# A change to a kernel

A Trainium2 kernel in raw Bass. Each change is traced through the code before it is run; then its result is given, and at the end why.

## The inputs

From the reference program:

~~~python
D_MODEL = 2048
BATCH = 1
SEQ = 512
DEPTH = 1
A_HEADS = 8
A_HEAD_DIM = 64
A_WIDTH = A_HEADS * 2 * A_HEAD_DIM
B_HEADS = 8
B_HEAD_DIM = 128
B_WIDTH = B_HEADS * B_HEAD_DIM
B_GROUPS = ((128, 1), (512, 4), (2048, 16))
C_WIDTH = 1024
C_CONV = 3
N_BRANCH = 3
Q_BLOCK = 128
N_ALIBI = A_HEADS + len(B_GROUPS) * B_HEADS
RMS_EPS = 1e-6
SPLIT_SIZES = ([A_WIDTH] * 4
               + [B_WIDTH] * (3 * len(B_GROUPS))
               + [B_WIDTH]
               + [C_WIDTH] * 4
               + [N_BRANCH * D_MODEL])
N_IN = int(sum(SPLIT_SIZES))
SPLIT_POINTS = [int(v) for v in np.cumsum(SPLIT_SIZES)[:-1]]
kernel_name = "hybrid_diffattn_dilated_shortconv_gated_merge"
_drawn_inputs = setup_inputs
def setup_inputs(seed: int = 0) -> dict:
    key = jax.random.key(seed)
    ks = jax.random.split(key, 16)
    f32 = jnp.float32
    nrm = lambda k, shape, s: (jax.random.normal(k, shape, f32) * s).astype(f32)
    return {
        "x": nrm(ks[0], (BATCH, SEQ, D_MODEL), 1.0),
        "norm_g": 1.0 + nrm(ks[1], (DEPTH, D_MODEL), 0.02),
        "w_in": nrm(ks[2], (DEPTH, D_MODEL, N_IN), D_MODEL ** -0.5),
        "gate_b": nrm(ks[3], (DEPTH, N_BRANCH * D_MODEL), 0.02),
        "lambda_q1": nrm(ks[4], (DEPTH, A_HEAD_DIM), 0.1),
        "lambda_k1": nrm(ks[5], (DEPTH, A_HEAD_DIM), 0.1),
        "lambda_q2": nrm(ks[6], (DEPTH, A_HEAD_DIM), 0.1),
        "lambda_k2": nrm(ks[7], (DEPTH, A_HEAD_DIM), 0.1),
        "subln_g": 1.0 + nrm(ks[8], (DEPTH, 2 * A_HEAD_DIM), 0.02),
        "conv_w": nrm(ks[9], (DEPTH, C_CONV, C_WIDTH), C_CONV ** -0.5),
        "w_branch_a": nrm(ks[10], (DEPTH, A_WIDTH, D_MODEL), A_WIDTH ** -0.5),
        "w_branch_b": nrm(ks[11], (DEPTH, B_WIDTH, D_MODEL), B_WIDTH ** -0.5),
        "w_branch_c": nrm(ks[12], (DEPTH, C_WIDTH, D_MODEL), C_WIDTH ** -0.5),
        "w_out": nrm(ks[13], (DEPTH, D_MODEL, D_MODEL), D_MODEL ** -0.5),
        "final_g": 1.0 + nrm(ks[14], (D_MODEL,), 0.02),
    }
def setup_inputs(seed=0):
    import zlib
    import numpy as np
    out = dict(_drawn_inputs(seed))
    spreads = {}
    factors = {'norm_g': 3.526,
     'gate_b': 8.0,
     'lambda_q1': 2.884,
     'lambda_k1': 7.938,
     'lambda_q2': 8.0,
     'lambda_k2': 3.275,
     'subln_g': 8.0,
     'final_g': 2.784}
    for name, (base, spread) in spreads.items():
        noise = np.random.default_rng([zlib.crc32(name.encode()), seed]).standard_normal(out[name].shape)
        drawn = base * np.exp(spread * noise) if base else spread * noise
        out[name] = __import__('jax').numpy.asarray(drawn.astype(out[name].dtype))
    for name, factor in factors.items():
        out[name] = (out[name] * factor).astype(out[name].dtype)
    return out
~~~

## The kernel

This version passes the check below. Parts that the changes do not touch are left out, as marked.

~~~python
import math
from contextlib import ExitStack
import concourse.bass as bass
from concourse import mybir
P = 128
D = 2048
T = 512
KT = D // P
HEADS = 8
HU = 8 * P
RING = 3
NBLK1, NBLK2, NBLK3 = 18, 6, 16
NHU1, NHU2 = 36, 9
W1 = HEADS * NHU1
W2 = KT * NHU2
W3 = 2 * NBLK3
LAM_INIT = 0.8 - 0.6 * math.exp(-0.3 * 0)
EPS = 1e-6
FAR = 1e30
SCALE_A = 64 ** -0.5
SCALE_B = 128 ** -0.5
C_MA, C_M0, C_M12, C_ID, C_ONE, C_SL = 0, 512, 512 + 515, 1283, 1283 + 128, 1283 + 256
C_END = C_SL + 4 * HEADS
S_G, S_GB, S_SUB, S_CONV, S_FG = 0, 16, 64, 65, 89
S_END = 105
Y_ITEMS = [2, 2, 2, 1, 2, 1, 1, 1, 0]
M_ITEMS = [0, 0, 0, 0, 2, 2, 2, 2, 0]
N_Y, N_M = 12, 8
AQ, AK, AV, AZ, Q0, K0, Q1, K1, Q2, K2, V0, V1, V2, BZ, CB, CC, CX, CZ = range(NBLK1)
def first_merged_ring():
    ticks, y = [], 0
    for t in range(NHU2):
        items = [("y", y + m) for m in range(Y_ITEMS[t])]
        y += Y_ITEMS[t]
        ticks.append(items + [("w", W1 + RING + t)])
    return ticks
def last_merged_ring():
    ticks, m = [], 0
    for t in range(NHU2):
        ticks.append([("w", W1 + (KT - 1) * NHU2 + RING + t)] + [("m", m + x) for x in range(M_ITEMS[t])])
        m += M_ITEMS[t]
    return ticks
R_FIRST = W1 + RING
R_LAST = W1 + N_Y + (KT - 1) * NHU2 + RING
PLACE = {x: R_FIRST + n for n, x in enumerate(x for tick in first_merged_ring() for x in tick)}
PLACE |= {x: R_LAST + n for n, x in enumerate(x for tick in last_merged_ring() for x in tick)}
R_OUT = R_LAST + NHU2 + N_M
SPLIT = [AQ, AK, Q0, K0]
STAGED = SPLIT + [AV, V0, V1, V2]
TURN_P, TURN_V = [5, 8, 11, 14], [7, 10, 13]
TURN_SPLIT = [0, 1, 2, 3, 4, 5, 7, 8, 11, 14]
SPLIT_AT = (0, 8, 10)
FIRST_UNITS = [(0, 0), (1, 0), (0, 1), (1, 1)]
X_LOADS = [(0, 1), (1, 1)] + [(k, 2) for k in range(2, KT, 2)]
SQ_VECTOR, SQ_SCALAR = [9, 10], list(range(11, KT))
SQ_POOL = [k for k in range(KT) if k not in SQ_VECTOR + SQ_SCALAR]
X_ADDS = len(SQ_VECTOR + SQ_SCALAR)
BY_POOL = [3, 7, 11, 15]
BY_VECTOR = [k for k in range(KT) if k not in BY_POOL]
def program(nc, wst, x_t, cols_d, lam_d, const_d, out_d):
    f32, f32r = mybir.dt.float32, mybir.dt.float32r
    ALU, ACT, AX = mybir.AluOpType, mybir.ActivationFunctionType, mybir.AxisListType
    y_dram = nc.dram_tensor("y_dram", (3 * HEADS, P, T), f32, kind="Internal").ap()
    m_dram = nc.dram_tensor("m_dram", (KT, P, T), f32, kind="Internal").ap()
    with ExitStack() as ctx:
        def sb_in(c):
            return lambda name, shape, dt=f32: c.enter_context(nc.sbuf_tensor(name, shape, dt))
        def sem(name):
            return ctx.enter_context(nc.semaphore(name))
        sb = sb_in(ctx)
        act_hi, act_lo = sb("act_hi", [P, KT, T], f32r), sb("act_lo", [P, KT, T], f32r)
        raw = [sb(f"raw{i}", [P, HU]) for i in range(RING)]
        w_hi = [sb(f"w_hi{i}", [P, HU], f32r) for i in range(RING)]
        w_lo = [sb(f"w_lo{i}", [P, HU], f32r) for i in range(RING)]
        rstd = sb("rstd", [P, T])
        cols = sb("cols", [P, S_END])
        eps = sb("eps", [P, 1])
        lam_col = sb("lam_col", [P, 1])
        gsub = sb("gsub", [P, 1])
        ones = sb("ones", [P, P])
        ident = sb("ident", [P, P])
        with ExitStack() as c1:
            s1 = sb_in(c1)
            masks = s1("masks", [P, C_ID])
            slopes = s1("slopes", [P, 4 * HEADS])
            slope = s1("slope", [P, 4])
            taps = s1("taps", [P, 3])
            lam_in = s1("lam_in", [1, 4 * 64])
            lam_w = s1("lam_w", [1, 2 * 64])
            lam_s = s1("lam_s", [1, 8])
            nmax, sums, rsum = s1("nmax", [P, 2]), s1("sums", [P, 2]), s1("rsum", [P, 2])
            small_words = C_ID + 4 * HEADS + 7 + 6 * 64 + 8 + 6 + 64
            stage = [s1(f"stage{n}", [P, T]) for n in range(2)]
            z = s1("z", [P, T])
            cb, cc, cx = s1("cb", [P, T]), s1("cc", [P, T]), s1("cx", [P, T])
            blk = {b: stage[b % 2] for b in STAGED} | {AZ: z, BZ: z, CZ: z, CB: cb, CC: cc, CX: cx}
            for b in (Q1, K1, Q2, K2):
                blk[b] = s1(f"qk{b}", [P, T])
            qk_hi = {b: s1(f"qk_hi{b}", [P, T], f32r) for b in SPLIT}
            qk_lo = {b: s1(f"qk_lo{b}", [P, T], f32r) for b in SPLIT}
            v_hi, v_lo = s1("v_hi", [P, 4, P], f32r), s1("v_lo", [P, 4, P], f32r)
            v_g = {g: s1(f"v_g{g}", [P, 4, P]) for g in (1, 2)}
            pt_hi, pt_lo = s1("pt_hi", [P, 16 * P], f32r), s1("pt_lo", [P, 16 * P], f32r)
            pt_g = s1("pt_g", [P, 2, 4, P])
            sq_hi, sq_lo = s1("sq_hi", [P, T], f32r), s1("sq_lo", [P, T], f32r)
            ones_r = s1("ones_r", [P, P], f32r)
            th, tmp_a, o_a = s1("th", [P, T]), s1("tmp_a", [P, T]), s1("o_a", [P, T])
            sq_a, inv_a = th, tmp_a
            sc, pr = s1("sc", [P, 2 * T]), s1("pr", [P, 6 * P])
            y_a, y_b = s1("y_a", [P, T]), s1("y_b", [P, T])
            y_c = y_b
            u = s1("u", [P, T + 2])
            sc_a = sc[:, :].rearrange("p (m q) -> p m q", m=2)
            pt_a = [t[:, :].rearrange("p (n q) -> p n q", n=4) for t in (pt_hi, pt_lo)]
            pt_b = [t[:, :].rearrange("p (n c b) -> p n c b", n=4, c=4) for t in (pt_hi, pt_lo)]
        with ExitStack() as c0:
            s0 = sb_in(c0)
            s0("below", [P, small_words])
            x_raw = s0("x_raw", [P, KT, T])
            xacc, xacc_pool = s0("xacc", [P, T]), s0("xacc_pool", [P, T])
        with ExitStack() as c2:
            s2 = sb_in(c2)
            gate = [s2(f"gate{b}", [P, T]) for b in range(3)]
            merged = s2("merged", [P, T])
            y_hi, y_lo = s2("y_hi", [P, 3 * HEADS, T], f32r), s2("y_lo", [P, 3 * HEADS, T], f32r)
        with ExitStack() as c3:
            s3 = sb_in(c3)
            s3("kept", [P, 4 * T])
            res = s3("res", [P, KT, T])
            rsq = [s3(f"rsq{i}", [P, T]) for i in range(RING)]
            racc = s3("racc", [P, T])
            frstd = s3("frstd", [P, T])
            fcol = s3("fcol", [P, 4])
        pb = [ctx.enter_context(nc.psum_tensor(f"proj{i}", [P, T], f32)) for i in range(RING)]
        sc_ps = [ctx.enter_context(nc.psum_tensor(f"sc_ps{i}", [P, T], f32)) for i in range(2)]
        tr_ps = [ctx.enter_context(nc.psum_tensor(f"tr_ps{i}", [P, T], f32)) for i in range(2)]
        o_ps = ctx.enter_context(nc.psum_tensor("o_ps", [P, T], f32))
        cols_in, lam_ones_in, const_in = sem("cols_in"), sem("lam_ones_in"), sem("const_in")
        x_in = [sem(f"x_in{i}") for i in range(len(X_LOADS))]
        res_in = sem("res_in")
        raw_in = [sem(f"raw_in{i}") for i in range(RING)]
        y_stored = [sem(f"y_stored{b}") for b in range(3)]
        m_stored = sem("m_stored")
        out_stored = sem("out_stored")
        hi_done, lo_done, pe_used = sem("hi_done"), sem("lo_done"), sem("pe_used")
        evac_done = sem("evac_done")
        xh_done, xl_done = sem("xh_done"), sem("xl_done")
        xsq_done, xacc_add, ss_done, std_done = sem("xsq_done"), sem("xacc_add"), sem("ss_done"), sem("std_done")
        pool_sq, pool_add = sem("pool_sq"), sem("pool_add")
        sq_split = sem("sq_split")
        qh_done, ql_done, t_hi = sem("qh_done"), sem("ql_done"), sem("t_hi")
        m15_hi, m15_lo = sem("m15_hi"), sem("m15_lo")
        lam_sum, lam_exp, lam_set, lam_bc = sem("lam_sum"), sem("lam_exp"), sem("lam_set"), sem("lam_bc")
        s_ready, s_free = sem("s_ready"), sem("s_free")
        t_ready, t_free = sem("t_ready"), sem("t_free")
        o_ready, o_free = sem("o_ready"), sem("o_free")
        biased, exp_done, p_ready = sem("biased"), sem("exp_done"), sem("p_ready")
        th_ready, sq_ready, sd_ready, y_ready = sem("th_ready"), sem("sq_ready"), sem("sd_ready"), sem("y_ready")
        gate_done, m_ready = sem("gate_done"), sem("m_ready")
        rsq_done, racc_done, rg_done = sem("rsq_done"), sem("racc_done"), sem("rg_done")
        fcol_done, frstd_ps, frstd_done, fin_ready = sem("fcol_done"), sem("frstd_ps"), sem("frstd_done"), sem("fin_ready")
        fin_pool = sem("fin_pool")
        dve_step = sem("dve_step")
        block = ctx.enter_context(nc.Block())
        def natural(ap):
            return ap
        def by_class(ap):
            return ap.rearrange("p (b c) -> p c b", c=4)
        def as_class(ap):
            return ap.rearrange("p (c b) -> p c b", c=4)
        @block.sync
        def _(sp):
            def load_w(slot, n):
                src = wst[n, :, :] if isinstance(n, int) else wst[bass.ds(n, 1), :, :].rearrange("o p f -> p (o f)")
                sp.dma_start(raw[slot][:, :], src).then_inc(raw_in[slot], 16)
            def load_pair(slot, dram, item):
                sp.dma_start(raw[slot][:, :].rearrange("p (t q) -> p t q", t=2),
                             dram[2 * item:2 * item + 2, :, :].rearrange("t p q -> p t q")).then_inc(raw_in[slot], 16)
            sp.dma_start(cols[:, :], cols_d).then_inc(cols_in, 16)
            for g, (k, n) in enumerate(X_LOADS):
                if k in SPLIT_AT:
                    load_w(SPLIT_AT.index(k), SPLIT_AT.index(k))
                sp.dma_start(x_raw[:, k:k + n, :], x_t[k:k + n, :, :].rearrange("k p t -> p k t")).then_inc(x_in[g], 16)
            sp.dma_start(masks[:, :], const_d[:, 0:C_ID]).then_inc(const_in, 16)
            sp.dma_start(ident[:, :], const_d[:, C_ID:C_ID + P]).then_inc(const_in, 16)
            sp.dma_start(slopes[:, :], const_d[:, C_SL:C_END]).then_inc(const_in, 16)
            with sp.Fori(1, W1 // RING + 1) as i:
                for s in range(RING):
                    sp.wait_ge(lo_done, RING * i + s - RING + 1)
                    load_w(s, RING * i + s)
            for b in range(2):
                sp.wait_ge(y_stored[b], 16 * (HEADS + 1))
            r = W1 + RING
            for kind, n in [x for tick in first_merged_ring() for x in tick]:
                sp.wait_ge(lo_done, r - RING + 1)
                if kind == "y":
                    if n == N_Y - 1:
                        sp.wait_ge(y_stored[2], 16 * (HEADS + 1))
                    load_pair(r % RING, y_dram, n)
                else:
                    load_w(r % RING, n)
                r += 1
            n0 = W1 + NHU2 + RING
            with sp.Fori(0, (KT - 2) * NHU2 // RING) as i:
                for s in range(RING):
                    sp.wait_ge(lo_done, RING * i + (r + s - RING + 1))
                    load_w((r + s) % RING, RING * i + (n0 + s))
            r += (KT - 2) * NHU2
            for kind, n in [x for tick in last_merged_ring() for x in tick]:
                sp.wait_ge(lo_done, r - RING + 1)
                if kind == "m" and n < N_M - 1:
                    sp.wait_ge(m_stored, 16 * (2 * n + 3))
                    load_pair(r % RING, m_dram, n)
                elif kind == "m":
                    sp.wait_ge(m_stored, 16 * KT)
                    sp.dma_start(raw[r % RING][:, 0:T], m_dram[KT - 2, :, :]).then_inc(raw_in[r % RING], 16)
                else:
                    load_w(r % RING, n)
                r += 1
            n0 = W1 + W2 + RING
            left = W3 - RING
            with sp.Fori(0, left // RING) as i:
                for s in range(RING):
                    sp.wait_ge(lo_done, RING * i + (r + s - RING + 1))
                    load_w((r + s) % RING, RING * i + (n0 + s))
            for s in range(left - left % RING, left):
                sp.wait_ge(lo_done, r + s - RING + 1)
                load_w((r + s) % RING, n0 + s)
            for n, k in enumerate(BY_POOL):
                sp.wait_ge(fin_pool, n + 1)
                sp.dma_start(out_d[k, :, :], res[:, k, :]).then_inc(out_stored, 16)
            sp.wait_ge(out_stored, 16 * KT)
        @block.gpsimd
        def _(pool):
            for n, k in enumerate(SQ_POOL):
                pool.wait_ge(xl_done, k + 1)
                dst = xacc_pool[:, :] if n == 0 else x_raw[:, k, :]
                nc.gpsimd.tensor_tensor(dst, x_raw[:, k, :], x_raw[:, k, :], ALU.mult).then_inc(pool_sq, 1)
                if n:
                    pool.wait_ge(pool_sq, n + 1)
                    if n > 1:
                        pool.wait_ge(pool_add, n - 1)
                    nc.gpsimd.tensor_tensor(xacc_pool[:, :], xacc_pool[:, :], x_raw[:, k, :], ALU.add).then_inc(pool_add, 1)
            pool.wait_ge(rsq_done, 1)
            nc.gpsimd.tensor_copy(racc[:, :], rsq[0][:, :]).then_inc(racc_done, 1)
            def add_squares(m, s):
                pool.wait_ge(rsq_done, 3 * m + (2 + s))
                pool.wait_ge(racc_done, 3 * m + (1 + s))
                nc.gpsimd.tensor_tensor(racc[:, :], racc[:, :], rsq[(1 + s) % RING][:, :], ALU.add).then_inc(racc_done, 1)
            with pool.Fori(0, 4) as m:
                for s in range(3):
                    add_squares(m, s)
            for s in range(2):
                add_squares(4, s)
            pool.wait_ge(frstd_done, 1)
            for k in BY_POOL:
                nc.gpsimd.tensor_tensor(res[:, k, :], res[:, k, :], frstd[:, :], ALU.mult).then_inc(fin_pool, 1)
        @block.tensor
        def _(pe):
            pe.sem_inc(pe_used, RING)
            def three(out, w_h, w_l, a_h, a_l, first, last):
                nc.tensor.matmul(out, w_h, a_h, start=first, stop=False)
                nc.tensor.matmul(out, w_h, a_l, start=False, stop=False)
                return nc.tensor.matmul(out, w_l, a_h, start=False, stop=last)
            def multiply(bank, slot, m_hi, m_lo, k0, first, last, fresh=False):
                for k in range(8):
                    if fresh:
                        pe.wait_ge(xl_done, k0 + k + 1)
                    ws = slice(k * P, (k + 1) * P)
                    end = three(pb[bank][:, :], w_hi[slot][:, ws], w_lo[slot][:, ws], m_hi[:, k0 + k, :],
                                m_lo[:, k0 + k, :], first and k == 0, last and k == 7)
                end.then_inc(pe_used, 1)
            def scaled(i, b):
                pe.wait_ge(evac_done, NBLK1 * i + (RING + b + 1))
            def split_ready(i, b):
                pe.wait_ge(ql_done, len(SPLIT) * i + (SPLIT.index(b) + 1))
            def scores_a(i, q):
                n = P * (q + 1)
                split_ready(i, AK)
                pe.wait_ge(s_free, 9 * i + (q + 1))
                for step, (q_part, k_part) in enumerate(((qk_hi, qk_hi), (qk_hi, qk_lo), (qk_lo, qk_hi))):
                    for m in range(2):
                        rows, qs = slice(64 * m, 64 * m + 64), slice(P * q, P * q + P)
                        end = nc.tensor.matmul(sc_ps[m][:, 0:n], q_part[AQ][rows, qs], k_part[AK][rows, 0:n],
                                               start=step == 0, stop=step == 2)
                end.then_inc(s_ready, 1)
            def turn(i, idx, tiles):
                pe.wait_ge(t_free, 16 * i + (idx + 1))
                for n, tile in enumerate(tiles):
                    end = nc.tensor.transpose(tr_ps[idx % 2][:, n * P:(n + 1) * P], tile, ident[:, :])
                end.then_inc(t_ready, 1)
            def probs_a(i, q):
                pe.wait_ge(p_ready, 8 * i + (q + 1))
                turn(i, 1 + q, [pr[:, n * P:(n + 1) * P] for n in range(q + 1)])
            def values_a(i):
                pe.wait_ge(t_free, 16 * i + (2 + 5))
                pe.wait_ge(o_free, 2 * i + 1)
                for n in range(4):
                    end = three(o_ps[:, n * P:T], v_hi[:, n, :], v_lo[:, n, :], pt_a[0][:, n, n * P:T],
                                pt_a[1][:, n, n * P:T], n == 0, n == 3)
                end.then_inc(o_ready, 1)
            def squares_a(i):
                pe.wait_ge(sq_split, i + 1)
                pe.wait_ge(s_free, 9 * i + 5)
                nc.tensor.matmul(sc_ps[0][:, :], ones_r[:, :], sq_hi[:, :], start=True, stop=False)
                nc.tensor.matmul(sc_ps[0][:, :], ones_r[:, :], sq_lo[:, :], start=False, stop=True).then_inc(s_ready, 1)
            def scores_b(i, c):
                scaled(i, K2)
                pe.wait_ge(s_free, 9 * i + (6 + c))
                qs = slice(c * P, (c + 1) * P)
                for g, (q, k) in enumerate(((Q0, K0), (Q1, K1), (Q2, K2))):
                    if g == 0:
                        three(sc_ps[0][:, :], qk_hi[q][:, qs], qk_lo[q][:, qs], qk_hi[k][:, :], qk_lo[k][:, :], True, True)
                    else:
                        end = nc.tensor.matmul(sc_ps[1][:, (g - 1) * P:g * P], blk[q][:, qs], blk[k][:, qs],
                                               start=True, stop=True)
                end.then_inc(s_ready, 1)
            def probs_b(i, c):
                pe.wait_ge(p_ready, 8 * i + (5 + c))
                turn(i, TURN_P[c], [pr[:, n * P:(n + 1) * P] for n in range(4)])
                turn(i, TURN_P[c] + 1, [pr[:, n * P:(n + 1) * P] for n in range(4, 6)])
            def values_b(i):
                pe.wait_ge(t_free, 16 * i + (2 + 16))
                pe.wait_ge(o_free, 2 * i + 2)
                for g in (1, 2):
                    for c in range(4):
                        nc.tensor.matmul(o_ps[:, c * P:(c + 1) * P], v_g[g][:, c, :], pt_g[:, g - 1, c, :],
                                         start=g == 1 and c == 0, stop=False)
                for n in range(4):
                    bs = slice(32 * n, min(32 * n + 64, P))
                    end = three(as_class(o_ps[:, :])[:, :, bs], v_hi[:, n, :], v_lo[:, n, :], pt_b[0][:, n, :, bs],
                                pt_b[1][:, n, :, bs], False, n == 3)
                end.then_inc(o_ready, 1)
            def quarter(tile):
                return [tile[:, n * P:(n + 1) * P] for n in range(4)]
            def first_blocks():
                for n, (w, half) in enumerate(FIRST_UNITS):
                    pe.wait_ge(evac_done, w + 1)
                    pe.wait_ge(lo_done, n + 1)
                    multiply(w, n % RING, act_hi, act_lo, 8 * half, half == 0, half == 1, fresh=w == 0)
                pe.wait_ge(lam_ones_in, 16 * 2)
                pe.wait_ge(xacc_add, X_ADDS)
                nc.tensor.matmul(o_ps[:, :], ones[:, :], xacc[:, :], start=True, stop=True).then_inc(ss_done, 1)
                pe.wait_ge(lam_set, 1)
                pe.wait_ge(const_in, 16 * 3)
                nc.tensor.matmul(tr_ps[0][:, 0:1], ones[0:1, :], lam_s[0:1, 4:5], start=True,
                                 stop=True).then_inc(lam_bc, 1)
# ... lines 348 to 381 left out
            blocks(0, 2)
            with pe.Fori(1, HEADS) as i:
                blocks(i, 0)
            def merge_block(evac, ready, y_needed=(0, 0, 0)):
                for b in range(3):
                    pe.wait_ge(evac_done, evac + (b + 1))
                    for half in range(2):
                        pe.wait_ge(lo_done, ready[2 * b + half])
                        multiply(b, (2 * b + half) % RING, act_hi, act_lo, 8 * half, half == 0, half == 1)
                for b in range(3):
                    pe.wait_ge(evac_done, evac + (b + 4))
                    pe.wait_ge(lo_done, ready[6 + b])
                    if y_needed[b]:
                        pe.wait_ge(lo_done, y_needed[b])
                    multiply(b, (6 + b) % RING, y_hi, y_lo, 8 * b, True, True)
            evac0 = NBLK1 * HEADS
            merge_block(evac0, [W1 + t + 1 if t < RING else PLACE["w", W1 + t] + 1 for t in range(NHU2)],
                        [PLACE["y", 4 * b + 3] + 1 for b in range(3)])
            with pe.Fori(1, KT - 1) as j:
                merge_block(NBLK2 * j + evac0, [NHU2 * j + (W1 + N_Y + t + 1) for t in range(NHU2)])
            n_last = W1 + (KT - 1) * NHU2
            merge_block(NBLK2 * (KT - 1) + evac0,
                        [n_last + N_Y + t + 1 if t < RING else PLACE["w", n_last + t] + 1 for t in range(NHU2)])
            evac0 += NBLK2 * KT
            n0 = W1 + W2
            def out_block(bank, slot, evac, ready):
                pe.wait_ge(evac_done, evac + 1)
                for half in range(2):
                    for sem_, value in ready[half]:
                        pe.wait_ge(sem_, value)
                    multiply(bank, (slot + half) % RING, act_hi, act_lo, 8 * half, half == 0, half == 1)
            out_block(0, 0, evac0, [[(lo_done, PLACE["w", n0] + 1), (lo_done, PLACE["m", 3] + 1)],
                                    [(lo_done, PLACE["w", n0 + 1] + 1), (lo_done, PLACE["m", 7] + 1), (m15_lo, 1)]])
            def out_round(m):
                for s in range(3):
                    at = [R_OUT + 2 * s + half for half in range(2)]
                    ready = [[(lo_done, 6 * m + x)] for x in at]
                    out_block((1 + s) % RING, (2 + 2 * s) % RING, 3 * m + (evac0 + 1 + s), ready)
# ... lines 420 to 436 left out
        def _(act):
# ... lines 438 to 440 left out
            for b in range(3):
                act.sem_inc(y_stored[b], 16)
            act.sem_inc(m_stored, 16)
            def split_hi(slot_raw, slot_w, used, loads):
                act.wait_ge(raw_in[slot_raw], 16 * loads)
                act.wait_ge(pe_used, used)
                nc.scalar.activation(w_hi[slot_w][:, :], raw[slot_raw][:, :], ACT.Copy).then_inc(hi_done, 1)
            def split_hi_pair(slot_raw, dst, item, loads):
                act.wait_ge(raw_in[slot_raw], 16 * loads)
                nc.scalar.activation(dst[:, 2 * item:2 * item + 2, :].rearrange("p t q -> p (t q)"),
                                     raw[slot_raw][:, :], ACT.Copy).then_inc(hi_done, 1)
            def split_1(i, t):
                split_hi(t % RING, t % RING, NHU1 * i + (t + RING + 1), (NHU1 // RING) * i + (t // RING + 2))
            def square_x(k):
                act.wait_ge(xl_done, k + 1)
                nc.scalar.activation(x_raw[:, k, :], x_raw[:, k, :], ACT.Square).then_inc(xsq_done, 1)
# ... lines 457 to 469 left out
            def root_of_mean():
                act.wait_ge(ss_done, 1)
                nc.scalar.activation(rstd[:, :], o_ps[:, :], ACT.Sqrt, scale=1.0 / D, bias=eps[:, :]).then_inc(std_done, 1)
            def exps(i, idx, tile, spans, scale):
                act.wait_ge(biased, 8 * i + (idx + 1))
                for m, (lo, hi) in enumerate(spans):
                    end = nc.scalar.activation(tile[:, lo:hi], tile[:, lo:hi], ACT.Exp, scale=scale,
                                               bias=nmax[:, m:m + 1], accum_out=sums[:, m:m + 1])
                end.then_inc(exp_done, 1)
            def turned(i, idx, dst, n):
                assert idx in TURN_SPLIT
                act.wait_ge(t_ready, 16 * i + (idx + 1))
                nc.scalar.activation(dst, tr_ps[idx % 2][:, 0:n * P].rearrange("p (n q) -> p n q", n=n),
                                     ACT.Copy).then_inc(t_hi, 1)
            def split_block(i, w):
                act.wait_ge(evac_done, NBLK1 * i + (RING + w + 1))
                nc.scalar.activation(qk_hi[w][:, :], blk[w][:, :], ACT.Copy).then_inc(qh_done, 1)
            def tanh_half(i, w):
                act.wait_ge(evac_done, NBLK1 * i + (RING + w + 1))
                nc.scalar.activation(th[:, :], blk[w][:, :], ACT.Tanh, scale=0.5).then_inc(th_ready, 1)
            def store_y(i, b, tile):
                act.dma_start(y_dram[bass.ds(i + HEADS * b, 1), :, :].rearrange("o p q -> p (o q)"), tile[:, :]).then_inc(y_stored[b], 16)
            def head(i):
                fresh = isinstance(i, int)
                for w in range(NBLK1):
# ... lines 495 to 528 left out
                    if w == 9:
                        act.wait_ge(y_ready, 2 * i + 1)
                        store_y(i, 0, y_a)
                    if w == 15:
                        act.wait_ge(o_free, 2 * i + 3)
                        store_y(i, 1, y_b)
                    if w == CZ:
                        act.wait_ge(y_ready, 2 * i + 2)
                        store_y(i, 2, y_c)
            head(0)
            with act.Fori(1, HEADS) as i:
                head(i)
            def tanh_gate(done, b, col):
                act.wait_ge(evac_done, done)
                nc.scalar.activation(gate[b][:, :], gate[b][:, :], ACT.Tanh, scale=0.5, bias=col).then_inc(gate_done, 1)
            evac0 = NBLK1 * HEADS + RING
            r = W1 + RING
            for t, tick in enumerate(first_merged_ring()):
# ... lines 547 to 587 left out
            def split_3(m, t):
                a, b = r + 2 + t, n + 2 + t
                split_hi(a % RING, b % RING, 6 * m + (b + 1), 2 * m + (a // RING + 1))
            def square_out(evac, k, s, rounds):
                if isinstance(k, int):
                    x_k, g_k = res[:, k, :], cols[:, S_FG + k:S_FG + k + 1]
                else:
                    x_k = res[:, bass.ds(k, 1), :].rearrange("p o q -> p (o q)")
                    g_k = cols[:, bass.ds(k + S_FG, 1)]
                if rounds is not None:
                    act.wait_ge(racc_done, rounds)
                act.wait_ge(evac_done, evac)
                nc.scalar.activation(rsq[s][:, :], x_k, ACT.Square).then_inc(rsq_done, 1)
                act.wait_ge(rsq_done, k + 1)
                nc.scalar.activation(x_k, x_k, ACT.Copy, scale=g_k).then_inc(rg_done, 1)
            evac1 = NBLK1 * HEADS + NBLK2 * KT + RING
            for t in range(2):
                a, b = r + t, n + t
                split_hi(a % RING, b % RING, b + 1, a // RING + 1)
            square_out(evac1 + 1, 0, 0, None)
            def out_round(m, splits):
                for s in range(3):
                    for half in range(2):
                        if 2 * s + half < splits:
                            split_3(m, 2 * s + half)
                    k = 3 * m + (1 + s)
                    square_out(3 * m + (evac1 + 2 + s), k, (1 + s) % RING,
                               None if isinstance(m, int) and k < RING else 3 * m + (s - 1))
# ... lines 616 to 627 left out
        def _(dve):
            steps = {"base": 0, "n": 0, "i": 0, "per": 0}
            def link(ins):
                steps["n"] += 1
                ins.then_inc(dve_step, 1)
                done = steps["base"] + steps["n"]
                dve.wait_ge(dve_step, steps["per"] * steps["i"] + done if steps["per"] else done)
            def enter(i, per):
                steps.update(i=i, per=per, base=steps["base"] + steps["n"], n=0)
            def leave(count):
                assert steps["n"] == steps["per"], steps
                steps.update(base=steps["base"] + steps["per"] * count, n=0, i=0, per=0)
# ... lines 640 to 645 left out
            def split_lo(slot_raw, slot_w, hi):
                dve.wait_ge(hi_done, hi)
                tt(w_lo[slot_w][:, :], raw[slot_raw][:, :], w_hi[slot_w][:, :].bitcast(f32), ALU.subtract).then_inc(lo_done, 1)
            def split_lo_pair(slot_raw, lo, hi_part, item, hi):
                dve.wait_ge(hi_done, hi)
                tt(lo[:, 2 * item:2 * item + 2, :].rearrange("p t q -> p (t q)"), raw[slot_raw][:, :],
                   hi_part[:, 2 * item:2 * item + 2, :].rearrange("p t q -> p (t q)").bitcast(f32), ALU.subtract).then_inc(lo_done, 1)
            def split_1(i, t):
                split_lo(t % RING, t % RING, NHU1 * i + (t + RING + 1))
            def x_low(k):
                dve.wait_ge(xh_done, k + 1)
                stt(act_lo[:, k, :], x_raw[:, k, :], cols[:, S_G + k:S_G + k + 1], act_hi[:, k, :].bitcast(f32),
                    ALU.mult, ALU.subtract).then_inc(xl_done, 1)
            def add_squares_x(k):
                n = (SQ_VECTOR + SQ_SCALAR).index(k)
                if k in SQ_VECTOR:
                    link(tt(xacc[:, :] if n == 0 else x_raw[:, k, :], x_raw[:, k, :], x_raw[:, k, :], ALU.mult))
                else:
                    dve.wait_ge(xsq_done, SQ_SCALAR.index(k) + 1)
                if n > 1:
                    dve.wait_ge(xacc_add, n - 1)
                if n:
                    tt(xacc[:, :], xacc[:, :], x_raw[:, k, :], ALU.add).then_inc(xacc_add, 1)
# ... lines 669 to 684 left out
                    ts(lam_s[:, 4:5], lam_s[:, 6:7], LAM_INIT, None, ALU.add).then_inc(lam_set, 1)
            split_1(0, 0)
            for k in SQ_VECTOR + SQ_SCALAR:
                add_squares_x(k)
            dve.wait_ge(xacc_add, X_ADDS - 1)
            dve.wait_ge(pool_add, len(SQ_POOL) - 1)
            tt(xacc[:, :], xacc[:, :], xacc_pool[:, :], ALU.add).then_inc(xacc_add, 1)
            def reciprocal_root():
                dve.wait_ge(std_done, 1)
                nc.vector.memset(u[:, 0:2], 0.0)
                nc.vector.tensor_copy(ones_r[:, :], ones[:, :])
                link(nc.vector.reciprocal(rstd[:, :], rstd[:, :]))
                dve.wait_ge(lam_bc, 1)
                nc.vector.tensor_copy(lam_col[:, :], tr_ps[0][:, 0:1])
            classed = {Q0, Q1, K1, Q2, K2, V1, V2}
            def scale_block(i, w):
                late = isinstance(i, int) and w == 0
                dve.wait_ge(pe_used, NHU1 * i + (2 * w + 2 + late + RING))
                if w in classed:
                    ins = tt(as_class(blk[w][:, :]), by_class(pb[w % RING][:, :]), by_class(rstd[:, :]), ALU.mult)
                else:
                    ins = tt(blk[w][:, :], pb[w % RING][:, :], rstd[:, :], ALU.mult)
                ins.then_inc(evac_done, 1)
            def bias_a(i, q):
                n = P * (q + 1)
                dve.wait_ge(s_ready, 9 * i + (q + 1))
                if q:
                    dve.wait_ge(p_ready, 8 * i + q)
                for m in range(2):
                    end = stt(sc_a[:, m, 0:n], masks[:, C_MA + T - n:C_MA + T], slope[:, 0:1], sc_ps[m][:, 0:n], ALU.mult, ALU.add)
                end.then_inc(s_free, 1)
                dve.wait_ge(s_free, 9 * i + (q + 2))
                link(nc.vector.reduce_max(rsum[:, :], sc_a[:, :, 0:n], AX.X))
                ts(nmax[:, :], rsum[:, :], -SCALE_A, None, ALU.mult).then_inc(biased, 1)
            def norm_a(i, q):
                n = P * (q + 1)
                dve.wait_ge(exp_done, 8 * i + (q + 1))
                link(nc.vector.reciprocal(rsum[:, :], sums[:, :]))
                link(tt(rsum[:, 1:2], rsum[:, 1:2], lam_col[:, :], ALU.mult))
                link(ts(tmp_a[:, 0:n], sc_a[:, 1, 0:n], rsum[:, 1:2], None, ALU.mult))
                stt(pr[:, 0:n], sc_a[:, 0, 0:n], rsum[:, 0:1], tmp_a[:, 0:n], ALU.mult, ALU.subtract).then_inc(p_ready, 1)
            def bias_b(i, c):
                dve.wait_ge(s_ready, 9 * i + (6 + c))
                if c:
                    dve.wait_ge(p_ready, 8 * i + (4 + c))
                m0 = C_M0 + 3 - c
                stt(sc[:, 0:T], masks[:, m0:m0 + T], slope[:, 1:2], sc_ps[0][:, :], ALU.mult, ALU.add)
                for g in (1, 2):
                    end = stt(sc[:, (3 + g) * P:(4 + g) * P], masks[:, C_M12 + (g - 1) * P:C_M12 + g * P],
                              slope[:, 1 + g:2 + g], sc_ps[1][:, (g - 1) * P:g * P], ALU.mult, ALU.add)
                end.then_inc(s_free, 1)
                dve.wait_ge(s_free, 9 * i + (7 + c))
                link(nc.vector.reduce_max(rsum[:, 0:1], sc[:, 0:6 * P], AX.X))
                ts(nmax[:, 0:1], rsum[:, 0:1], -SCALE_B, None, ALU.mult).then_inc(biased, 1)
            def norm_b(i, c):
                dve.wait_ge(exp_done, 8 * i + (5 + c))
                link(nc.vector.reciprocal(rsum[:, 0:1], sums[:, 0:1]))
                ts(pr[:, :], sc[:, 0:6 * P], rsum[:, 0:1], None, ALU.mult).then_inc(p_ready, 1)
            def turned(i, idx, hi_part, dst, n):
                dve.wait_ge(t_hi, len(TURN_SPLIT) * i + (TURN_SPLIT.index(idx) + 1))
                tt(dst, tr_ps[idx % 2][:, 0:n * P].rearrange("p (n q) -> p n q", n=n), hi_part.bitcast(f32),
                   ALU.subtract).then_inc(t_free, 1)
            def turned_whole(i, idx, dst, n):
                dve.wait_ge(t_ready, 16 * i + (idx + 1))
                nc.vector.tensor_copy(dst, tr_ps[idx % 2][:, 0:n * P].rearrange("p (n q) -> p n q", n=n)).then_inc(t_free, 1)
            def split_block(i, w):
                dve.wait_ge(qh_done, len(SPLIT) * i + (SPLIT.index(w) + 1))
                tt(qk_lo[w][:, :], blk[w][:, :], qk_hi[w][:, :].bitcast(f32), ALU.subtract).then_inc(ql_done, 1)
            def silu(i, idx, w):
                dve.wait_ge(th_ready, 3 * i + (idx + 1))
                link(stt(blk[w][:, :], th[:, :], 1.0, blk[w][:, :], ALU.add, ALU.mult))
            def head(i):
                fresh = isinstance(i, int)
                link(nc.vector.tensor_copy(slope[:, :], slopes[:, bass.ds(4 * i, 4)]))
                link(nc.vector.tensor_copy(taps[:, :], cols[:, bass.ds(3 * i + S_CONV, 3)]))
                for w in range(NBLK1):
                    if 3 <= w < 7:
                        norm_a(i, w - 3)
                    if 11 <= w < 15:
                        norm_b(i, w - 11)
                    if not (fresh and w < 2):
                        split_1(i, 2 * w)
                    if fresh and w == 0:
                        split_1(i, 1)
                        split_1(i, 2)
                        reciprocal_root()
                    if w == 4:
                        silu(i, 0, AZ)
                    if w == 12:
                        turned(i, TURN_V[0], v_hi[:, :, :], v_lo[:, :, :], 4)
                    if w in (13, 14):
                        turned_whole(i, TURN_V[w - 12], v_g[w - 12][:, :, :], 4)
                    if w == 14:
                        silu(i, 1, BZ)
                    if w == 9:
                        dve.wait_ge(sd_ready, i + 1)
                        link(nc.vector.reciprocal(inv_a[:, :], inv_a[:, :]))
                        link(stt(o_a[:, :], o_a[:, :], gsub[:, :], inv_a[:, :], ALU.mult, ALU.mult))
                        dve.wait_ge(y_stored[0], 16 * i + 16)
                        stt(y_a[:, :], o_a[:, :], 0.5, blk[AZ][:, :], ALU.mult, ALU.mult).then_inc(y_ready, 1)
                    scale_block(i, w)
                    if not (fresh and w == 0):
                        split_1(i, 2 * w + 1)
                    if w in SPLIT:
                        split_block(i, w)
                    if 2 <= w < 6:
                        bias_a(i, w - 2)
                    if 10 <= w < 14:
                        bias_b(i, w - 10)
                    if w == 3:
                        turned(i, 0, v_hi[:, :, :], v_lo[:, :, :], 4)
                    if 3 <= w < 7:
                        q = w - 3
                        turned(i, 1 + q, *[t[:, 0:q + 1, q * P:(q + 1) * P] for t in pt_a], q + 1)
                    if 11 <= w < 15:
                        c = w - 11
                        turned(i, TURN_P[c], *[t[:, :, c, :] for t in pt_b], 4)
                        turned_whole(i, TURN_P[c] + 1, pt_g[:, :, c, :], 2)
                    if w == 7:
                        dve.wait_ge(o_ready, 2 * i + 1)
                        nc.vector.tensor_copy(o_a[:, :], o_ps[:, :]).then_inc(o_free, 1)
                        dve.wait_ge(sq_ready, i + 1)
                        tt(sq_lo[:, :], sq_a[:, :], sq_hi[:, :].bitcast(f32), ALU.subtract).then_inc(sq_split, 1)
                    if w == 8:
                        dve.wait_ge(s_ready, 9 * i + 5)
                        ts(sq_a[:, :], sc_ps[0][:, :], 1.0 / P, EPS, ALU.mult, ALU.add).then_inc(s_free, 1)
                    if w == 15:
                        dve.wait_ge(o_ready, 2 * i + 2)
                        dve.wait_ge(y_stored[1], 16 * i + 16)
                        dve.wait_ge(y_stored[2], 16 * i + 16)
                        stt(y_b[:, :].rearrange("p (b c) -> p b c", c=4), o_ps[:, :].rearrange("p (c b) -> p b c", c=4), 0.5,
                            blk[BZ][:, :].rearrange("p (b c) -> p b c", c=4), ALU.mult, ALU.mult).then_inc(o_free, 1)
                    if w == CX:
                        dve.wait_ge(evac_done, NBLK1 * i + (RING + CX + 1))
                        link(tt(u[:, 2:T + 2], blk[CC][:, :], blk[CX][:, :], ALU.mult))
                        link(ts(blk[CC][:, :], u[:, 2:T + 2], taps[:, 2:3], None, ALU.mult))
                        link(stt(blk[CC][:, :], u[:, 1:T + 1], taps[:, 1:2], blk[CC][:, :], ALU.mult, ALU.add))
                        link(stt(blk[CC][:, :], u[:, 0:T], taps[:, 0:1], blk[CC][:, :], ALU.mult, ALU.add))
                        link(tt(blk[CC][:, :], blk[CC][:, :], blk[CB][:, :], ALU.mult))
                    if w == CZ:
                        silu(i, 2, CZ)
                        dve.wait_ge(y_stored[2], 16 * i + 16)
                        dve.wait_ge(y_stored[1], 16 * i + 32)
                        stt(y_c[:, :], blk[CC][:, :], 0.5, blk[CZ][:, :], ALU.mult, ALU.mult).then_inc(y_ready, 1)
            dve.wait_ge(const_in, 16 * 3)
            before = steps["n"]
            head(0)
            links = steps["n"] - before - 1
            with dve.Fori(1, HEADS) as i:
                enter(i - 1, links)
                head(i)
                leave(HEADS - 1)
            def merge(j, t, used, gates):
                if t in (1, 3, 5):
                    b = t // 2
                    dve.wait_ge(pe_used, used)
                    tt(gate[b][:, :], pb[b][:, :], rstd[:, :], ALU.mult).then_inc(evac_done, 1)
                if t >= 6:
                    b = t - 6
                    dve.wait_ge(pe_used, used)
                    dve.wait_ge(gate_done, gates)
                    stt(gate[b][:, :], gate[b][:, :], 1.0, pb[b][:, :], ALU.add, ALU.mult).then_inc(evac_done, 1)
                    if b == 1:
                        dve.wait_ge(evac_done, NBLK2 * j + (NBLK1 * HEADS + RING + 5))
                        link(tt(gate[0][:, :], gate[0][:, :], gate[1][:, :], ALU.add))
                    if b == 2:
                        dve.wait_ge(evac_done, NBLK2 * j + (NBLK1 * HEADS + RING + 6))
                        dve.wait_ge(m_stored, 16 * j + 16)
                        tt(merged[:, :], gate[0][:, :], gate[2][:, :], ALU.add).then_inc(m_ready, 1)
            n_last = W1 + (KT - 1) * NHU2
            for b in range(3):
                dve.wait_ge(y_stored[b], 16 * (HEADS + 1))
            r = W1 + RING
            for t, tick in enumerate(first_merged_ring()):
                for kind, n in tick:
                    if kind == "y":
                        split_lo_pair(r % RING, y_lo, y_hi, n, r + 1)
                    else:
                        split_lo(r % RING, n % RING, r + 1)
                    r += 1
                merge(0, t, W1 + RING + t + 1, 3)
            with dve.Fori(1, KT - 1) as j:
                enter(j - 1, 1)
                for t in range(NHU2):
                    split_lo(t % RING, t % RING, NHU2 * j + (W1 + N_Y + RING + t + 1))
                    merge(j, t, NHU2 * j + (W1 + RING + t + 1), 3 * j + 3)
                leave(KT - 2)
            r = R_LAST
            for t, tick in enumerate(last_merged_ring()):
                for kind, n in tick:
                    if kind == "w":
                        split_lo(r % RING, n % RING, r + 1)
                    elif n < N_M - 1:
                        split_lo_pair(r % RING, act_lo, act_hi, n, r + 1)
                    else:
                        dve.wait_ge(hi_done, r + 1)
                        tt(act_lo[:, KT - 2, :], raw[r % RING][:, 0:T], act_hi[:, KT - 2, :].bitcast(f32),
                           ALU.subtract).then_inc(lo_done, 1)
                    r += 1
                merge(KT - 1, t, n_last + RING + t + 1, 3 * KT)
            dve.wait_ge(m15_hi, 1)
            tt(act_lo[:, KT - 1, :], merged[:, :], act_hi[:, KT - 1, :].bitcast(f32), ALU.subtract).then_inc(m15_lo, 1)
            r, n = R_OUT, W1 + W2 + RING
            def add_residual(used, bank, blk_i):
                dve.wait_ge(pe_used, used)
                x_i = res[:, blk_i, :] if isinstance(blk_i, int) else res[:, bass.ds(blk_i, 1), :].rearrange("p o q -> p (o q)")
                stt(x_i, pb[bank][:, :], 0.5, x_i, ALU.mult, ALU.add).then_inc(evac_done, 1)
            for t in range(2):
                split_lo((r + t) % RING, (n + t) % RING, r + t + 1)
            dve.wait_ge(res_in, 16)
            add_residual(n + 2, 0, 0)
            def out_round(m, splits):
                for s in range(3):
                    for half in range(2):
                        t = 2 * s + half
                        if t < splits:
                            split_lo((r + 2 + t) % RING, (n + 2 + t) % RING, 6 * m + (r + 2 + t + 1))
                    add_residual(6 * m + (n + 2 + 2 * s + 2), (1 + s) % RING, 3 * m + (1 + s))
            with dve.Fori(0, 4) as m:
                out_round(m, 6)
            out_round(4, 3)
            dve.wait_ge(std_done, 2)
            nc.vector.reciprocal(fcol[:, :], fcol[:, :]).then_inc(fcol_done, 1)
            dve.wait_ge(frstd_done, 1)
            for k in BY_VECTOR:
                tt(res[:, k, :], res[:, k, :], frstd[:, :], ALU.mult).then_inc(fin_ready, 1)
def kernel(**inputs):
    import numpy as np
    import concourse.bacc as bacc
    from concourse.bass_utils import run_bass_kernel_spmd
    def get(name):
        return np.ascontiguousarray(inputs[name])
    const = np.zeros((P, C_END), np.float32)
    p = np.arange(P)[:, None]
    dist = p + (T - P) - np.arange(T)[None, :]
    const[:, C_MA:C_MA + T] = np.where(dist >= 0, dist, FAR)
    dist = 4 * p + 3 - np.arange(515)[None, :]
    const[:, C_M0:C_M0 + 515] = np.where((dist >= 0) & (dist <= 128), dist, FAR)
    dist = 4 * (p - np.arange(P)[None, :])
    const[:, C_M12:C_M12 + P] = np.where(dist >= 0, dist, FAR)
    const[:, C_M12 + P:C_M12 + 2 * P] = np.where((dist >= 0) & (dist % 16 == 0), dist, FAR)
    const[:, C_ID:C_ID + P] = np.eye(P)
    const[:, C_ONE:C_ONE + P] = 1.0
    slopes = 2.0 ** (-8.0 * np.arange(1, 4 * HEADS + 1) / (4 * HEADS))
    for h in range(HEADS):
        const[:, C_SL + 4 * h] = -slopes[h] / SCALE_A
        for g in range(3):
            const[:, C_SL + 4 * h + 1 + g] = -slopes[HEADS + g * HEADS + h] / SCALE_B
    def units(w, half):
        return w[half * 8 * P:(half + 1) * 8 * P].reshape(8, P, -1, P).transpose(2, 1, 0, 3).reshape(-1, P, HU)
    w_in = get("w_in")[0]
    wi = [units(w_in, half) for half in range(2)]
    wb = [units(get(f"w_branch_{x}")[0], 0) for x in "abc"]
    wo = [units(get("w_out")[0], half) for half in range(2)]
    nb = HEADS
    order = [0, nb, 2 * nb, 3 * nb]
    b0 = 4 * nb
    order += [b0, b0 + nb, b0 + 3 * nb, b0 + 4 * nb, b0 + 6 * nb, b0 + 7 * nb]
    order += [b0 + 2 * nb, b0 + 5 * nb, b0 + 8 * nb, b0 + 9 * nb]
    c0 = b0 + 10 * nb
    order += [c0, c0 + nb, c0 + 2 * nb, c0 + 3 * nb]
    g0 = c0 + 4 * nb
    wst = np.empty((W1 + W2 + W3, P, HU), np.float32)
    n = 0
    for h in range(HEADS):
        for b in order:
            for half in range(2):
                wst[n] = wi[half][b + h]
                n += 1
    for n_first, (w, half) in enumerate(FIRST_UNITS):
        wst[n_first] = wi[half][order[w]]
    for j in range(KT):
        for b in range(3):
            for half in range(2):
                wst[n] = wi[half][g0 + b * KT + j]
                n += 1
        for b in range(3):
            wst[n] = wb[b][j]
            n += 1
    for j in range(NBLK3):
        for half in range(2):
            wst[n] = wo[half][j]
            n += 1
    x_t = np.ascontiguousarray(get("x")[0].T).reshape(KT, P, T)
    cols = np.concatenate([
        get("norm_g")[0].reshape(KT, P).T,
        get("gate_b")[0].reshape(3, KT, P).transpose(2, 1, 0).reshape(P, 48),
        get("subln_g")[0].reshape(P, 1),
        get("conv_w")[0].reshape(3, HEADS, P).transpose(2, 1, 0).reshape(P, 24),
        get("final_g").reshape(KT, P).T], axis=1)
    lam = np.stack([get(f"lambda_{x}")[0] for x in ("q1", "k1", "q2", "k2")]).reshape(1, 256)
    arrays = {"wst": wst, "x_t": x_t, "cols_d": np.ascontiguousarray(cols), "lam_d": lam, "const_d": const}
    nc = bacc.Bacc("TRN2", target_bir_lowering=False, num_devices=1)
    args = [nc.dram_tensor(k, a.shape, mybir.dt.from_np(a.dtype), kind="ExternalInput").ap() for k, a in arrays.items()]
    args.append(nc.dram_tensor("out_0", (KT, P, T), mybir.dt.float32, kind="ExternalOutput").ap())
    program(nc, *args)
    r = run_bass_kernel_spmd(nc, [arrays], core_ids=[0])
    return r.results[0]["out_0"].reshape(D, T).T.reshape(1, T, D)
~~~

## The check

Each version is built for the chip and then run in the instruction-level simulator with its race detector on. The run must end, and the outputs must be finite and agree with the reference within bounds. A version can fail by a data race, a semaphore race, a deadlock, NaN or inf, wrong values, a read of memory that it has not written, or a refusal by the build. The simulator fills memory that was never written with NaN and refuses most reads of bytes that still belong to an earlier tile.

## Change 1, to the kernel above

~~~diff
--- before.py
+++ after.py
@@ -23,8 +23,8 @@
 C_END = C_SL + 4 * HEADS
 S_G, S_GB, S_SUB, S_CONV, S_FG = 0, 16, 64, 65, 89
 S_END = 105
-Y_ITEMS = [2, 2, 2, 1, 2, 1, 1, 1, 0]
-M_ITEMS = [0, 0, 0, 0, 2, 2, 2, 2, 0]
+Y_ITEMS = [1, 2, 2, 2, 2, 2, 1, 0, 0]
+M_ITEMS = [0, 0, 0, 0, 1, 2, 2, 2, 1]
 N_Y, N_M = 12, 8
 AQ, AK, AV, AZ, Q0, K0, Q1, K1, Q2, K2, V0, V1, V2, BZ, CB, CC, CX, CZ = range(NBLK1)
 def first_merged_ring():
@@ -90,6 +90,8 @@
             lam_s = s1("lam_s", [1, 8])
             nmax, sums, rsum = s1("nmax", [P, 2]), s1("sums", [P, 2]), s1("rsum", [P, 2])
             small_words = C_ID + 4 * HEADS + 7 + 6 * 64 + 8 + 6 + 64
+            y_b, y_a = s1("y_b", [P, T]), s1("y_a", [P, T])
+            y_c = y_b
             stage = [s1(f"stage{n}", [P, T]) for n in range(2)]
             z = s1("z", [P, T])
             cb, cc, cx = s1("cb", [P, T]), s1("cc", [P, T]), s1("cx", [P, T])
@@ -107,8 +109,6 @@
             th, tmp_a, o_a = s1("th", [P, T]), s1("tmp_a", [P, T]), s1("o_a", [P, T])
             sq_a, inv_a = th, tmp_a
             sc, pr = s1("sc", [P, 2 * T]), s1("pr", [P, 6 * P])
-            y_a, y_b = s1("y_a", [P, T]), s1("y_b", [P, T])
-            y_c = y_b
             u = s1("u", [P, T + 2])
             sc_a = sc[:, :].rearrange("p (m q) -> p m q", m=2)
             pt_a = [t[:, :].rearrange("p (n q) -> p n q", n=4) for t in (pt_hi, pt_lo)]
@@ -852,8 +852,6 @@
                         dve.wait_ge(m_stored, 16 * j + 16)
                         tt(merged[:, :], gate[0][:, :], gate[2][:, :], ALU.add).then_inc(m_ready, 1)
             n_last = W1 + (KT - 1) * NHU2
-            for b in range(3):
-                dve.wait_ge(y_stored[b], 16 * (HEADS + 1))
             r = W1 + RING
             for t, tick in enumerate(first_merged_ring()):
                 for kind, n in tick:
@@ -862,6 +860,9 @@
                     else:
                         split_lo(r % RING, n % RING, r + 1)
                     r += 1
+                if t == 1:
+                    for b in range(3):
+                        dve.wait_ge(y_stored[b], 16 * (HEADS + 1))
                 merge(0, t, W1 + RING + t + 1, 3)
             with dve.Fori(1, KT - 1) as j:
                 enter(j - 1, 1)
@@ -871,6 +872,8 @@
                 leave(KT - 2)
             r = R_LAST
             for t, tick in enumerate(last_merged_ring()):
+                if t >= 6:
+                    merge(KT - 1, t, n_last + RING + t + 1, 3 * KT)
                 for kind, n in tick:
                     if kind == "w":
                         split_lo(r % RING, n % RING, r + 1)
@@ -881,7 +884,8 @@
                         tt(act_lo[:, KT - 2, :], raw[r % RING][:, 0:T], act_hi[:, KT - 2, :].bitcast(f32),
                            ALU.subtract).then_inc(lo_done, 1)
                     r += 1
-                merge(KT - 1, t, n_last + RING + t + 1, 3 * KT)
+                if t < 6:
+                    merge(KT - 1, t, n_last + RING + t + 1, 3 * KT)
             dve.wait_ge(m15_hi, 1)
             tt(act_lo[:, KT - 1, :], merged[:, :], act_hi[:, KT - 1, :].bitcast(f32), ALU.subtract).then_inc(m15_lo, 1)
             r, n = R_OUT, W1 + W2 + RING
~~~

### Trace

1. The diff, hunk by hunk:
   - `Y_ITEMS` and `M_ITEMS` re-time the 12 y pairs and 8 m items over the first and last merged rings. They touch `PLACE`, raw slots, `raw_in`, `hi_done` and `lo_done`.
   - `y_b`, then `y_a`, move in region c1 from before `u` to before `stage`; `y_c` stays an alias of `y_b`.
   - The old declaration is removed.
   - On the vector queue, the three `y_stored` waits move from before the first merged ring to tick 1, after that tick's splits and before `merge(0, 1, ...)`.
   - In the last ring, `merge` for ticks 6, 7 and 8 goes before the tick's splits, and for ticks 0 to 5 stays after them.

2. Item counts. New `Y_ITEMS` sum: 1+2+2+2+2+2+1 = 12 = `N_Y`. New `M_ITEMS` sum: 1+2+2+2+1 = 8 = `N_M`. A tick holds at most three entries, the same as RING. `PLACE` and the printed SP and vector loops derive from the lists, and `R_OUT`, built from the unchanged `N_Y` and `N_M`, is unchanged.

3. Can PE starve for y? Items by tick are 0; 1,2; 3,4; 5,6; 7,8; 9,10; 11. `y_needed` asks for item 3 (tick 2), 7 (tick 4) and 11 (tick 6), for PE units 6, 7 and 8. `merge(0, 6)` needs unit 6 only, after tick 6's splits, and units 7 and 8 come later. No cycle here.

4. Does an m pair overwrite `act_hi` while PE reads it? In the last ring the weight entry of a tick comes first and reuses the w slot of unit t, so its `pe_used` wait covers unit t, if the unseen scalar loop keeps the shown `split_hi` form. Item 0 (k 0,1) at tick 4 follows unit 4, the last half-0 gate unit. Items 1 and 2 follow unit 5; item 4 (k 8,9) comes at tick 6, after unit 5, the last half-1 unit. Item 7 moves to tick 8, and PE waits for `PLACE["m", 7] + 1`. The order stays sufficient.

5. Do early merges at ticks 6 to 8 deadlock? The third entry r of tick 6 needs `lo_done >= r - 2`, which the last split of tick 5 supplies. The scalar queue can therefore complete tick 6's splits, and any tanh placed behind them, without tick 6's vector splits. PE unit 6 needs the weight split at tick 3; units 7 and 8 need those of ticks 4 and 5. `merge(15, 8)` waits for `m_stored` 16*15+16 = 256, the initial 16 plus 15 stores; item 7's load waits for the same 256. The reorder closes on those counts.

6. Space in c1: the total is the same set of tensors, so no growth. Words before `y_b`: 1283+32+4+3+256+128+8+6 = 1720. Apart from alignment padding, `y_b` is now [1720, 2232), `y_a` is [2232, 2744), and `stage` starts at 2744. Everything from `stage` to `pr` shifts by 1024 words.

7. Against c0: `small_words` is 1784, so `x_raw` is [1784, 9976), followed by `xacc` and `xacc_pool`. Do `y_a` or `y_b` hit live x data? `y_a` is first written at w = 9 and `y_b` at w = 15. The vector queue has then passed `std_done`, which follows the sum of `xacc`, itself behind `wait_ge(pool_add, len(SQ_POOL) - 1)` and the last x squares. `ones_r` and `u`, written in `reciprocal_root`, lie above 20000. Closed by those waits.

8. Against c2: three gates take [0, 1536), `merged` [1536, 2048), `y_hi` [2048, 14336) and `y_lo` [14336, 26624). Before the change `y_a` was [22584, 23096) and `y_b` [23096, 23608), both inside `y_lo` index 16 to 18. Only the vector engine writes `y_lo`, and its three waits stood ahead of every such write. After the change `y_b` overlaps `merged` in 328 words and `y_hi[:, 0, :]` in [2048, 2232), 184 words. `y_a` overlaps `y_hi` index 0 and 1. Alignment padding would only slide `y_b` further into `y_hi`.

9. Gates and `merged`: `merge(0, 1)` is the first vector gate write and stands after the moved waits; `merged` is written at tick 8. The two early `y_lo` ticks write items 0 to 2, [14336, 17408), holding `pt` data whose PE reads ended before `o_ready`. Those are covered.

10. Who writes `y_hi` item 0 (index 0 and 1, words 2048 to 3071)? The scalar engine, by `split_hi_pair`: it waits `raw_in[slot_raw]`, then writes `dst[:, 2 * item:2 * item + 2, :]`. It has neither a `pe_used` nor a `y_stored` wait. Is the last store of `y_c` finished by then?
   - That store is `act.dma_start(y_dram[...], tile[:, :]).then_inc(y_stored[b], 16)`, b = 2, head 7, issued at w = CZ; its source is `y_b`.
   - SP loads item 0 at r = 291. It waits `y_stored[0]` and `y_stored[1]` for 144, and `lo_done` for 289. `y_stored[2]` is waited only at `n == N_Y - 1`, item 11.
   - `lo_done` 289 is vector unit t = 33 of head 7: 36*7+33+4 = 289. That is the second split of w = 16, before the CX products and before the `y_c` product. Item 0 may be in `raw[0]` before the `y_c` store is even issued.
   - The vector waits cannot help: the scalar write of item 0 precedes the vector split that reads it, and those waits now come two ticks later. Even in the old position they did not gate this scalar write.

11. Does the scalar queue order them itself? The DMA is issued from that queue but runs on the DMA engines; the Trainium skill's DMA page says only the full completion increment shows that the data has moved. Issue order therefore does not protect the source bytes. `y_a` is safe: its last store is counted in `y_stored[0]` 144, which SP awaits before item 0. The `y_b` store of branch 1 is likewise covered; only the `y_c` store is open.

12. The scalar merged loop is partly left out (lines 547 to 587). No `y_stored` wait is printed between head 7 and the loop header, and the helper has none. In the old layout `y_hi` ended at 14336, far below `y_b`, so no such wait was required of the scalar queue.

13. Weighing. The item lists, the moved vector waits and the early merges close. The overlap of `y_b` with `y_hi[:, 0, :]` leaves the DMA read of the last `y_c` tile unordered with the scalar write of y item 0, whose load can be ready before that store starts. The forecast is a data race in SBUF at the passage from head 7 to the first merged ring, possibly also a corrupted stored y. The remaining doubt is an unseen scalar wait on `y_stored[2]`.

Verdict before the run: it fails with a data race (chance of passing: 22 in 100).

### Result

The version read memory that it had not written, or went out of bounds.

~~~text
RuntimeError: Attempt to read data for sbuf tensor y_b (id: 34) accessed memory that's potentially conflicting with
  - y_hi (line 67, 
~~~

## Trying a fix

Step 10 found it. The message is cut after `y_hi (line 67,`; its read of `y_b` (id: 34) is likely the last `y_c` store, refused once y item 0 owned those bytes. The scalar queue needs `y_stored[2]` at 144 before its first `y_hi` write.

~~~diff
--- before.py
+++ after.py
@@ -539,4 +539,5 @@
             with act.Fori(1, HEADS) as i:
                 head(i)
+            act.wait_ge(y_stored[2], 16 * (HEADS + 1))
             def tanh_gate(done, b, col):
                 act.wait_ge(evac_done, done)
~~~

The scalar wait stands after the last `store_y(i, 2, y_c)` and before any `y_hi` write; 144 is the initial 16 plus eight stores, so it can be met. The store depends only on work already queued, so no cycle arises. `y_a` and the branch 1 store are covered by the SP waits ahead of item 0. Layout and lists stay. Remaining risk: the left-out scalar loop and residual load under the re-timed lists, which the first fault may have hidden. Chance of passing: 85 in 100.

The patched version passed the check.

The run confirms the added order: with the scalar queue held at `y_stored[2]` 144, the version passes; it was not run on a chip. The patch cures the fault. That "before any `y_hi` write" holds is read partly from left-out scalar lines. Given up is the overlap of the last `y_c` store with the scalar work behind the wait; tick 0's first entry is y item 0, which needs the wait anyway. All hunks of change 1 stay, none tested alone.

## Why change 1 failed

The rule that decides the case is that bytes which a DMA of the scalar queue still reads may be overwritten by a compute instruction only behind a wait that shows its completion. The scalar write of y item 0 into `y_hi` had no such wait for the last `y_c` store, and the check reported the conflict as a refused read of `y_b`. Before the change, `y_b` lay in `y_lo`, whose only writer, the vector queue, first waited for all three `y_stored` at 144. A chip is exposed too: by the Trainium skill's DMA page only the full completion count proves that the data moved, so a wrong `y_dram` tile is possible.

The trace in hindsight. Steps 8, 10 and 11 reached the true pair and its mechanism; step 13 named the outcome wrongly: "a data race in SBUF" was taken as the label without asking which check meets the pair first. The stated check "refuses most reads of bytes that still belong to an earlier tile", and `y_b` and `y_hi` are differently named tensors sharing bytes. A store that reads late finds them under `y_hi`, so a refused read was a possible report beside a race.

The figures 291, 289 and t = 33 of step 10 recount correctly, as do the 184 words of step 8. The patched version keeps both item lists, the moved vector waits and the early merges, and ran to the end with them, which agrees with steps 3 to 5 and 9. The doubt in step 13 about "an unseen scalar wait on `y_stored[2]`" is answered by the runs: the version failed without the added wait and passed with it, so no left-out wait did its work.

To carry over. When a buffer that a DMA still reads is moved within overlapping regions, list each new tenant of its bytes and find the wait on the store's completion in the queue that first writes them, or one that this queue's own waits imply. If the tenants are differently named tensors, expect that this checker may report a refused read rather than a race.
